# A change to a kernel

A Trainium2 kernel in raw Bass. Each change is traced through the code before it is run; then its result is given, and at the end why.

## The inputs

From the reference program:

~~~python
D_MODEL = 1024
BATCH = 1
SEQ = 128
DEPTH = 2
DEC_BATCH = 1
DEC_SEQ = 512
PAST_LEN = 256
GRID_W = 64
HEAD_DIM = 64
W_A = D_MODEL // 4
W_B = D_MODEL // 2
W_C = D_MODEL - W_A - W_B
H_A = W_A // HEAD_DIM
HD_A = HEAD_DIM
RWKV_DECAY_LORA = 64
RWKV_ICLR_LORA = 64
RWKV_GATE_LORA = 128
DECAY_SCALE = 0.606531
H_B = W_B // HEAD_DIM
DV = HEAD_DIM
DK = HEAD_DIM // 2
ROPE_PAIRS = DK // 4
ROPE_BASE = 10000.0
Q_BLOCK = 128
LRU_BW = HEAD_DIM
LRU_BLOCKS = W_C // LRU_BW
CONV_W = 4
CONV_LEFT = 2
LRU_C = 8.0
PEER_HEADS = 8
PEER_N_KEYS = 128
PEER_TOPK = 16
PEER_DQ = 256
N_EXPERTS = PEER_N_KEYS ** 2
PEER_BLOCK = 128
D_IN = 3 * W_A + 3 * W_B + 2 * W_C
SPLIT_POINTS = (W_A, 2 * W_A, 3 * W_A, 3 * W_A + W_B, 3 * W_A + 2 * W_B, 3 * W_A + 3 * W_B, 3 * W_A + 3 * W_B + W_C)
RMS_EPS = 1e-6
GN_EPS = 64e-5
kernel_name = 'hybrid_diffusion_rwkv7_diffattn_rglru_peer_step'
~~~

The reference program's inputs, by name, type and shape:

~~~text
x_prompt: float32 [1, 128, 1024]
x_sample: float32 [1, 512, 1024]
c: float32 [1, 1024]
cache_k: float32 [1, 2, 8, 256, 64]
cache_v: float32 [1, 2, 8, 256, 64]
state_rwkv: float32 [1, 2, 2, 4, 64, 64]
state_lru: float32 [1, 2, 2, 256]
c_ctx: float32 [1024]
mod_w: float32 [2, 1024, 6144]
mod_b: float32 [2, 6144]
norm1_g: float32 [2, 1024]
norm2_g: float32 [2, 1024]
w_in: float32 [2, 1024, 2816]
w_out: float32 [2, 1024, 1024]
rwkv_w0: float32 [2, 2, 256]
rwkv_wA: float32 [2, 2, 1024, 64]
rwkv_wB: float32 [2, 2, 64, 256]
rwkv_a0: float32 [2, 2, 256]
rwkv_aA: float32 [2, 2, 1024, 64]
rwkv_aB: float32 [2, 2, 64, 256]
rwkv_gA: float32 [2, 1024, 128]
rwkv_gB: float32 [2, 128, 256]
rwkv_kk: float32 [2, 256]
rwkv_ka: float32 [2, 256]
rwkv_rk: float32 [2, 4, 64]
rwkv_ln_g: float32 [2, 256]
diff_lq1: float32 [2, 32]
diff_lk1: float32 [2, 32]
diff_lq2: float32 [2, 32]
diff_lk2: float32 [2, 32]
diff_subln_g: float32 [2, 64]
lru_conv_w: float32 [2, 4, 256]
lru_conv_b: float32 [2, 256]
lru_wa: float32 [2, 2, 4, 64, 64]
lru_ba: float32 [2, 2, 256]
lru_wx: float32 [2, 2, 4, 64, 64]
lru_bx: float32 [2, 2, 256]
lru_lambda: float32 [2, 2, 256]
peer_wq: float32 [2, 1024, 2048]
peer_keys: float32 [2, 8, 2, 128, 128]
peer_u: float32 [2, 16384, 1024]
peer_v: float32 [2, 16384, 1024]
final_norm_g: float32 [1024]
~~~

## The kernel

This version passes the check below. Parts that the changes do not touch are left out, as marked.

~~~python
import itertools
from contextlib import ExitStack
import numpy as np
import concourse.bass as bass
from concourse import mybir
F32 = mybir.dt.float32
U32 = mybir.dt.uint32
F32R = mybir.dt.float32r
BF16 = mybir.dt.bfloat16
ALU = mybir.AluOpType
ACT = mybir.ActivationFunctionType
AX = mybir.AxisListType
P = 128
D = 1024
DEPTH = 2
NS = 512
NPR = 128
NT = NS + NPR
TILES = NT // P
PAST = 256
GRID_W = 64
KC = D // P
HD = 64
# ... lines 24 to 30 left out
CH = 64
PH = 8
TOPK = 16
NKEY = 128
# ... lines 35 to 60 left out
        self.eng, self.sem, self.n = eng, sem, 0
# ... lines 62 to 73 left out
        self.nc, self.ctx, self.dram = nc, ctx, dram
        self.sems = []
        self.n = 0
    def sem(self, name):
        s = self.phase.enter_context(self.nc.semaphore(name))
        self.sems.append(s)
        return s
# ... lines 81 to 87 left out
            def _(pool):
                for x in self.gathers:
                    pool.dma_reset(range(x.num, x.num + 1))
                for a in runs:
                    b = a
                    while b in nums:
                        b += 1
                    pool.sem_clear(range(a, b))
        self.phase.close()
    def sb(self, st, name, shape, dt=F32):
        self.n += 1
        return st.enter_context(self.nc.sbuf_tensor(f"{name}_{self.n}", shape, dt))
class LayerVectors:
    def __init__(self, g, l):
        self.g, self.l = g, l
        self.loaded, self.done, self.ex, self.sp, self.lam_exp = (
            g.sem(x) for x in ("vectors_loaded", "lambda_steps", "lambda_exps", "softplus_steps", "lru_lambda_exp"))
# ... lines 105 to 108 left out
    def load(self, sync):
        sync.dma_start(self.g.vec[:, :], self.g.dram["vecs"][self.l]).then_inc(self.loaded, 16)
    def shifts(self, ve):
        g = self.g
        self.c = Counter(ve, self.done)
        ve.wait_ge(self.loaded, 16)
# ... lines 115 to 121 left out
    def exps(self, act):
        g, nc = self.g, self.g.nc
        act.wait_ge(self.loaded, 16)
# ... lines 125 to 129 left out
    def scalars(self, ve):
        g, c, v = self.g, self.c, self.v
        ve.wait_ge(self.ex, 1)
        c.then(ve.tensor_tensor(g.lam[:, 0:1], g.tiny[:, 2:3], g.tiny[:, 3:4], ALU.subtract))
        c.then(ve.tensor_tensor(g.lam[:, 0:1], g.lam[:, 0:1], v("laminit"), ALU.add))
        c.then(ve.tensor_scalar(g.lam[:, 1:2], g.lam[:, 0:1], -1.0, None, ALU.mult))
        c.then(ve.tensor_scalar(g.lam[:, 2:3], v("laminit"), -1.0, 1.0, ALU.mult, ALU.add))
        c.then(ve.tensor_tensor(g.lam[:, 3:4], g.lam[:, 2:3], v("sub"), ALU.mult))
        c.then(ve.tensor_scalar(g.omka[:, :], v("ka"), -1.0, 1.0, ALU.mult, ALU.add))
        ve.wait_ge(self.sp, 1)
        c.then(ve.tensor_scalar(g.nsp[:, :], g.nsp[:, :], -LRU_C, None, ALU.mult))
def split3(pe, out, lhs, rhs, start=True, stop=True):
    pe.matmul(out, lhs[1], rhs[0], start=start, stop=False)
    pe.matmul(out, lhs[0], rhs[1], start=False, stop=False)
# ... lines 144 to 232 stand in the diff
NLATE = NM - NEARLY
MG = 32
MC = P // MG
class Modulation:
    def __init__(self, g, st, weights, out, n, ring, name="mod"):
        self.g, self.weights, self.out, self.n = g, weights, out, n
        self.R = ring
        self.ring = g.sb(st, "mod_ring", [P, ring, MC, MP])
        self.rows = g.sb(st, "mod_rows", [P, 2, MP])
        self.w_in = [g.sem(f"{name}_w_loaded{i}") for i in range(ring)]
        self.used, self.row, self.turned, self.taken = (
            g.sem(f"{name}_{x}") for x in ("halves_used", "row_taken", "transposed", "columns_taken"))
    def load(self, sync, pieces):
        for i in pieces:
            for n in (2 * i, 2 * i + 1):
# ... lines 248 to 250 left out
                sync.dma_start(self.ring[:, n % self.R, :, :], self.weights(i)[:, kc:kc + MC, :]).then_inc(self.w_in[n % self.R], 16)
    def sums(self, pe, i):
        if i >= 2:
            pe.wait_ge(self.row, i - 1)
        for half in range(2):
            n = 2 * i + half
            pe.wait_ge(self.w_in[n % self.R], 16 * (n // self.R + 1))
# ... lines 258 to 261 left out
    def turn(self, pe, i):
        pe.wait_ge(self.row, i + 1)
        if i >= 1:
            pe.wait_ge(self.taken, i)
        for c in range(MP // P):
            mm = pe.matmul(self.g.ps[:, 7, 2 * c:2 * c + 2], self.rows[:, i % 2, c * P:(c + 1) * P], self.g.groups[:, :],
                           start=True, stop=True)
        mm.then_inc(self.turned, 1)
    def take_row(self, act, i):
# ... lines 271 to 273 left out
        self.g.nc.scalar.activation(self.rows[:, i % 2, :], self.g.ps[:, 5 + i % 2, :], ACT.Copy).then_inc(self.row, 1)
# ... lines 275 to 288 left out
def first_mod_stage(g):
    nc, d = g.nc, g.dram
    loaded, silu, padded, grouped = (g.sem(f"cond_{x}") for x in ("loaded", "silu", "padded", "groups_ready"))
# ... lines 292 to 294 left out
        def _(sync):
            sync.dma_start(g.keep[:, :], d["consts"][:, 0:NKEEP]).then_inc(loaded, 16)
            sync.dma_start(g.cond[:, :, :], d["cond"]).then_inc(loaded, 16)
            mod.load(sync, range(DEPTH * NEARLY))
            sync.dma_start(g.xT[:, :, :], d["x"]).then_inc(loaded, 16)
            sync.wait_ge(loaded, 48)
        @block.vector
        def _(ve):
            ve.memset(g.scond[:, :, :], 0.0).then_inc(padded, 1)
            ve.wait_ge(loaded, 32)
            ve.tensor_reduce(g.groups[:, :], g.ident.rearrange("p (j m) -> p m j", m=MG)[:, 0:2, :], AX.X, ALU.add).then_inc(grouped, 1)
        @block.scalar
        def _(act):
            act.wait_ge(loaded, 32)
            act.wait_ge(padded, 1)
            nc.scalar.activation(g.scond[:, :, 0:2], g.cond[:, :, :], ACT.Silu).then_inc(silu, 1)
            for i in range(DEPTH * NEARLY + 1):
                mod.on_scalar(act, i)
        @block.tensor
        def _(pe):
            pe.wait_ge(silu, 1)
            pe.wait_ge(grouped, 1)
            for i in range(DEPTH * NEARLY + 1):
                mod.on_tensor(pe, i)
def mod_shifts(g, c, products, first, n, norm):
    v, ve = g.v, c.eng
    c.then(ve.tensor_tensor(g.modT[:, first:first + n, :], products,
                            v("mod_b", first, first + n).unsqueeze(2).broadcast_to([P, n, 2]), ALU.add))
    i, name, part = norm
    c.then(ve.tensor_scalar(g.gain[:, i, :, :], g.modT[:, part * KC:(part + 1) * KC, :], 1.0, None, ALU.add))
    c.then(ve.tensor_tensor(g.gain[:, i, :, :], g.gain[:, i, :, :], v(name).unsqueeze(2).broadcast_to([P, KC, 2]), ALU.mult))
def norm_programs(g, st, name, out, gain, shift, squares, low=None, kept=None, roots=None, chunks=None):
# ... lines 327 to 331 left out
    raw = (lambda kc: out[:, kc, :]) if low is None else (lambda kc: t[:, kc % 3, :]) if kept is None else (lambda kc: kept[:, kc, :])
    def scalar_first(act):
        for kc in range(KC):
            nc.scalar.activation(squares[:, kc, :], g.xT[:, kc, :], ACT.Square).then_inc(sq_ready, 1)
    def scalar(act):
# ... lines 337 to 340 left out
        for kc in range(KC):
# ... lines 342 to 346 left out
            if low is not None:
                act.wait_ge(normed, 2 * kc + 1)
                nc.scalar.activation(out[:, kc, :], raw(kc), ACT.Copy).then_inc(normed, 1)
    def tensor(pe):
        for kc in range(KC):
# ... lines 352 to 355 left out
    def vector(ve):
        c = Counter(ve, steps)
        ve.wait_ge(sum_ready, KC)
        c.did(ve.tensor_scalar(rs[:, 0, :], g.flat[:, 0:NT], 1.0 / D, RMS_EPS, ALU.mult, ALU.add))
        ve.wait_ge(r_ready, 1)
        def lower(kc):
            ve.wait_ge(normed, 2 * kc + 2)
            ve.tensor_tensor(low[:, kc, :], raw(kc), out[:, kc, :].bitcast(F32), ALU.subtract).then_inc(lowed, 1)
        for kc in range(KC):
            if low is not None and kept is None and kc >= 3:
                ve.wait_ge(lowed, kc - 2)
            ve.tensor_tensor(raw(kc), g.xT[:, kc, :], rs[:, 0, :], ALU.mult).then_inc(scaled, 1)
            if low is not None and kc >= 1:
                lower(kc - 1)
        if low is not None:
# ... lines 371 to 389 stand in the diff
VP = 2 * P
ROPE = 8
class Recurrence:
    GATE_COLUMN = (5, 7, 10, 12)
    SEQS = ((0, NS), (NS, NT))
    def __init__(self, g, st, l):
# ... lines 396 to 401 left out
        self.last = g.sb(st, "last", [P, 2, CC])
# ... lines 403 to 409 left out
    def load(self, sync):
        sync.wait_ge(self.zero, 1)
        for q in range(2):
            for half in range(2):
                sync.dma_start(self.w[half * HD:(half + 1) * HD, q, :, :, half * HD:(half + 1) * HD],
                               self.g.dram["lru_w"][self.l, q, half]).then_inc(self.wl, 16)
    def store(self, sync):
        sync.wait_ge(self.finished, 2 * CC)
        sync.dma_start(self.g.dram["new_lru"][self.l], self.last[:, :, :]).then_inc(self.out_st, 16)
# ... lines 419 to 433 left out
        for u, first in enumerate(self.GATE_COLUMN):
# ... lines 435 to 444 left out
    def on_scalar(self, act, column, taken, vectors):
        nc, v = self.g.nc, self.g.v
        sums = self.g.flat[:, 1024 * PROJ_RING:1024 * PROJ_RING + NT]
# ... lines 448 to 452 left out
        for u, first in enumerate(self.GATE_COLUMN):
# ... lines 454 to 459 left out
        for u, first in enumerate(self.GATE_COLUMN):
# ... lines 461 to 475 left out
    def a_steps_of(self, u, root):
        before = [x for x in range(4) if self.GATE_COLUMN[x] + 1 <= self.GATE_COLUMN[u] + (2 if root else 1)]
# ... lines 478 to 481 left out
        if column in (2, 3):
            ve.wait_ge(taken, column - 1)
            self.convolve(ve, k, column - 2)
        for u, first in enumerate(self.GATE_COLUMN):
# ... lines 486 to 507 left out
        for u, first in enumerate(self.GATE_COLUMN):
# ... lines 509 to 516 left out
def proj_stage(g, l):
    nc, d, R, W = g.nc, g.dram, PROJ_RING, W_RING
    NV = VTOK // VP
    w_in = [g.sem(f"proj_w_loaded{i}") for i in range(W)]
    w_hi, w_lo, ready, taken, steps = (g.sem(f"proj_{x}") for x in ("w_high", "w_low", "sums_ready", "sums_taken", "lru_steps"))
    vt_ready, vt_taken = g.sem("vtok_ready"), g.sem("vtok_taken")
    loaded, rot, cosd, sind, added = (g.sem(f"rope_{x}") for x in ("consts_loaded", "rotated", "cos_done", "sin_done", "added"))
    with ExitStack() as st, nc.Block() as block:
        tmp = g.sb(st, "ropetmp", [P, 2, 2, NS])
        norm = norm_programs(g, st, "norm1", g.h2[0], lambda kc, c: g.gain[:, 0, kc, c:c + 1],
                             lambda kc, c: g.modT[:, kc, c:c + 1], g.proj, low=g.h2[1],
                             chunks=tmp[:, :, :, :].rearrange("p a b n -> p (a b n)")[:, 0:3 * NT].rearrange("p (s n) -> p s n", n=NT))
        raw = g.sb(st, "proj_raw", [P, W, KC, P])
        hi = g.sb(st, "proj_hi", [P, W, KC, P], F32R)
        lo = g.sb(st, "proj_lo", [P, W, KC, P], F32R)
# ... lines 532 to 538 left out
        def weights(n):
            if n < NPROJ:
                return d["w_proj"][l, n]
            i = (n - NPROJ) // 2
            at = i * VP + value_slots(i)[0].index(n % W) * P
            return d["w_v"][l, :, :, at:at + P]
# ... lines 545 to 551 left out
        def _(pool):
            lru.zero_weights(pool)
            pool.wait_ge(loaded, 32)
            pool.wait_ge(taken, NPROJ)
            for c in range(ROPE):
                if c >= 2:
                    pool.wait_ge(added, c - 1)
                pool.tensor_tensor(tmp[:, 0, c % 2, :], g.proj[:, Q0 + c, 0:NS], cs[:, 0, :], ALU.mult).then_inc(cosd, 1)
        @block.sync
        def _(sync):
            vectors.load(sync)
            for n in range(NW):
                if n >= W:
                    sync.wait_ge(w_lo, n - W + 1)
                sync.dma_start(raw[:, n % W, :, :], weights(n)).then_inc(w_in[n % W], 16)
                if n == W - 1:
                    lru.load(sync)
                    at = CI["cos"][0]
                    sync.dma_start(cs[:, :, :], d["consts"][:, at:at + 2 * NS]).then_inc(loaded, 16)
                    sync.dma_start(perm[:, :], d["consts"][:, CI["perm"][0]:CI["perm"][0] + P]).then_inc(loaded, 16)
            lru.store(sync)
        @block.scalar
        def _(act):
            def high(n):
                act.wait_ge(w_in[n % W], 16 * (n // W + 1))
                slot_free(act, n)
                nc.scalar.activation(hi[:, n % W, :, :], raw[:, n % W, :, :], ACT.Copy).then_inc(w_hi, 1)
            norm["scalar_first"](act)
            for n in range(R):
                high(n)
            norm["scalar"](act)
            high(R)
            vectors.exps(act)
            for n in range(NPROJ):
                lru.on_scalar(act, n, taken, vectors)
                high(n + W)
            for n in range(NPROJ + W, NW):
                high(n)
        @block.tensor
        def _(pe):
            norm["tensor"](pe)
            def chunk(n, h, kc):
                w = (hi[:, n % W, kc, :], lo[:, n % W, kc, :])
                return split3(pe, g.ps[:, 2 * (n % R) + h, 0:H2], w, [x[:, kc, h * H2:(h + 1) * H2] for x in g.h2],
                              start=(kc == 0), stop=(kc == KC - 1))
# ... lines 597 to 620 left out
            for i in range(NV):
                pe.wait_ge(w_lo, NPROJ + 2 * i + 2)
                at = value_slots(i)[1]
                for t in range(TILES):
                    n = i * TILES + t
                    bank = n % (2 * R)
# ... lines 627 to 638 left out
        def _(ve):
            k = Counter(ve, steps)
            def low(n):
                ve.wait_ge(w_hi, n + 1)
                ve.tensor_tensor(lo[:, n % W, :, :], raw[:, n % W, :, :], hi[:, n % W, :, :].bitcast(F32), ALU.subtract).then_inc(w_lo, 1)
# ... lines 644 to 677 left out
def head_sums(g, pe, src, ready, done, n_chunks=CA, first_bank=0):
    for c in range(n_chunks):
        pe.wait_ge(ready, c + 1)
        for bank, (a, b) in enumerate(((0, NS), (NS, NT))):
# ... lines 682 to 684 left out
def rwkv_prepare(g, l, keep, mod):
    nc, d, v = g.nc, g.dram, g.v
    ar, gt, pc = keep
    loaded, first, zs, z_tk = (g.sem(f"rwkv_{x}") for x in ("lora_loaded", "lora_in", "lora_summed", "lora_taken"))
# ... lines 689 to 691 left out
    with ExitStack() as st, nc.Block() as block:
# ... lines 693 to 702 left out
        def _(sync):
            sync.dma_start(wb[:, :, :], d["rwkv_B"][l]).then_inc(loaded, 16)
            sync.dma_start(gb[:, :], d["rwkv_gB"][l]).then_inc(loaded, 16)
            sync.dma_start(sc[:, :, :], d["consts"][:, CI["scanF"][0]:CI["scanF"][0] + 2 * NT]).then_inc(loaded, 16)
            mod.load(sync, range(2))
            sync.dma_start(g.kctx[:, :, :], d["cache_k"][l]).then_inc(caches, 16)
            sync.dma_start(g.vctx[:, :, :], d["cache_v"][l]).then_inc(caches, 16)
            mod.load(sync, range(2, MODS_FIRST))
            sync.dma_start(d["new_v"][l], g.vtok[:, TILES - 1, 256:VTOK]).then_inc(out_done, 16)
            sync.dma_start(d["new_k"][l], g.proj[:, B0:B0 + CB, NS:NT]).then_inc(out_done, 16)
            sync.wait_ge(caches, 32)
            sync.wait_ge(out_done, 32)
        @block.tensor
        def _(pe):
            pe.wait_ge(loaded, 48)
            n = 0
            def sums(lhs, rhs):
# ... lines 720 to 857 left out
def attention_parts(slot):
    u, part = divmod(slot, 3)
    parts = ([("scores", u, 0), ("values", u - 3, 0)],
             [("turn", u - 2, 0)],
             [("turn", u - 2, 1)])[part]
    return [(what, i, half) for what, i, half in parts
            if 0 <= i < len(UNITS) and (what != "values" or i % 2 == 1) and (what != "turn" or half < key_halves(i))]
assert PARTS_A_SLOT * len(SLOTS) >= 3 * (len(UNITS) + 3)
def mix_stage(g, l, keep):
    nc, d = g.nc, g.dram
# ... lines 868 to 873 stand in the diff
        g.sem(x) for x in ("scores_ready", "row_max_ready", "exps_ready", "weights_ready", "second_scaled"))
    comb, t_ready = g.sem("probs_combined"), g.sem("probs_transposed")
    pt_ready, o_ready, o_taken = g.sem("probsT_ready"), g.sem("attn_out_ready"), g.sem("attn_out_taken")
    A, B, C, W, S = 0, 1, 2, 3, 4
    OUT = CA * P
    with ExitStack() as st, nc.Block() as block:
        mask = g.sb(st, "mask", [P, 2, 2 * CH])
        low = g.sb(st, "low", [P, 3, CH])
# ... lines 882 to 887 left out
        sz = g.sb(st, "sz", [P, 2, CA, P])
# ... lines 889 to 913 left out
        def half_keys(u, k):
            return slice(k * KH, (k + 1) * KH) if key_halves(u) == 2 else slice(0, P)
        @block.sync
        def _(sync):
            sync.dma_start(mask[:, :, :], d["consts"][:, CI["maskF"][0]:CI["maskF"][0] + 4 * CH]).then_inc(loaded, 16)
            sync.dma_start(low[:, :, :], d["consts"][:, CI["lowF"][0]:CI["lowF"][0] + 3 * CH]).then_inc(loaded, 16)
# ... lines 920 to 926 stand in the diff
                sync.dma_start(d["new_rwkv"][l, h], sz[rows, :, :, h * HD:(h + 1) * HD]).then_inc(stored, 16)
            sync.wait_ge(stored, 32)
        @block.tensor
        def _(pe):
            def bh(dr, c, t):
                return g.proj[:, BH0 + 2 * dr + c, t * P:(t + 1) * P]
            def kh(dr, c, t):
                return g.proj[:, KH0 + 2 * dr + c, t * P:(t + 1) * P]
            def key_pairs(dr, h, t, bank, at):
                rows = slice(h * HD, (h + 1) * HD)
# ... lines 937 to 949 left out
            def hop(name, step, added):
                ts = [tile(step, dr) for dr in range(2)]
                if name == "pairs":
# ... lines 953 to 959 left out
                    key_pairs(0, 0, ts[0], C, 0).then_inc(ready, 1)
# ... lines 961 to 1065 left out
            def turn(u, k):
                pe.wait_ge(comb, u + 1)
                if half_count(u, k) >= 2:
                    pe.wait_ge(pt_ready, half_count(u, k) - 1)
                if u >= 2:
                    pe.wait_ge(o_taken, u // 2)
                keys = half_keys(u, k)
                for j in range((keys.stop - keys.start) // P):
                    at = keys.start + j * P
                    mm = pe.transpose(g.ps[:, W, j * P:(j + 1) * P], pd[:, u % 2, at:at + P], g.ident)
                mm.then_inc(t_ready, 1)
            def values(u):
                _, t = UNITS[u]
                pe.wait_ge(pt_ready, half_count(u, key_halves(u) - 1))
                n = 1 if t == TILES - 1 else (NS + PAST) // P
                for k in range(n):
                    for v in (u - 1, u):
                        h = UNITS[v][0]
                        col = slice(256 + h * HD, 256 + (h + 1) * HD)
                        if t == TILES - 1:
                            vk = g.vtok[:, t, col]
                        elif k < NS // P:
                            vk = g.vtok[:, k, col]
                        else:
                            vk = g.vctx[:, k - NS // P, h * HD:(h + 1) * HD]
                        base = (h % 2) * HD
# ... lines 1092 to 1104 stand in the diff
                elif name == "state0":
                    fill(A)
                nx += name in XSUMS
                na += name.startswith("square")
                for part in range(PARTS_A_SLOT * slot, PARTS_A_SLOT * (slot + 1)):
                    for what, u, k in attention_parts(part):
                        if what == "scores":
# ... lines 1112 to 1114 left out
                        else:
                            turn(u, k)
        @block.scalar
        def _(act):
# ... lines 1119 to 1124 left out
            def scale_second(u):
                act.wait_ge(r_ready, u + 1)
                nc.scalar.activation(flat_probs(u, 1), flat_probs(u, 1), ACT.Copy, scale=sm[:, u % 2, 3:4]).then_inc(scaled, 1)
            def take_turned(u, k):
# ... lines 1129 to 1132 left out
                nc.scalar.activation(pt[:, u % 2, keys], g.ps[:, W, 0:keys.stop - keys.start], ACT.Copy).then_inc(pt_ready, 1)
            def take_keys(n):
                act.wait_ge(bt_ready, n)
                nc.scalar.activation(bt[:, (n - 1) % 2, :, :].rearrange("p i n -> p (i n)"), g.ps[:, (B, C)[n % 2], :], ACT.Copy).then_inc(bt_taken, 1)
            def take(slot, step, name):
                if name.startswith("square"):
                    act.wait_ge(ready, slot + 1)
                    n = int(name[6:])
                    if n == 1:
                        nc.scalar.activation(pw, by_unit(A), ACT.Copy).then_inc(bya, 1)
                        take_keys(2 * step + 2)
                    else:
                        nc.scalar.activation(pwt[:, (n + 1) % 2, :, :], by_unit(C), ACT.Copy).then_inc(bya, 1)
                elif name == "lower":
                    take_keys(2 * step + 1)
                elif name == "inverse":
                    act.wait_ge(tok_ready, step + 1)
                    nc.scalar.activation(tv[:, :, :], g.ps[:, B, :].rearrange("p (i n) -> p i n", i=2), ACT.Copy).then_inc(tok_taken, 1)
            for slot, (step, name) in enumerate(SLOTS):
                take(slot, step, name)
                for virtual in range(PARTS_A_SLOT * slot, PARTS_A_SLOT * (slot + 1)):
                    u, part = divmod(virtual, 3)
# ... lines 1155 to 1162 left out
        def _(ve):
# ... lines 1164 to 1168 left out
            def take(step, name, sums):
# ... lines 1170 to 1189 left out
                elif name in XWITH:
                    ve.wait_ge(xready, sums)
                    ve.tensor_copy(pw.rearrange("p (d h) n -> p d h n", d=2), pair_sums[:, :, :, 0, :]).then_inc(byv, 1)
                    last = ve.tensor_tensor(x.rearrange("p (d h) n -> p d h n", d=2), x.rearrange("p (d h) n -> p d h n", d=2),
# ... lines 1194 to 1198 left out
                elif name == "inverse":
                    last = ve.tensor_tensor(x, x, by_unit(C), ALU.add)
                else:
                    i = int(name[-1])
                    if name.startswith("rhs"):
                        ve.wait_ge(tok_taken, step + 1)
                        last = ve.tensor_tensor(rh[:, :], tv[:, i, :], g.ps[:, A, 0:CA * P], ALU.add)
                    elif name.startswith("sa"):
                        last = ve.tensor_copy(sa[:, :], g.ps[:, B, 0:CA * P])
                    else:
                        o.then(ve.tensor_tensor(szt[:, :, :, :].rearrange("p d c n -> p d (c n)"), sz[:, :, :, :].rearrange("p d c n -> p d (c n)"),
                                                g.ps[:, B:C + 1, 0:CA * P], ALU.add))
                        for dr in range(2):
                            ch = 2 * ts[dr] + half(i, dr)
                            for c in range(CA):
                                last = ve.scalar_tensor_tensor(sz[:, dr, c, :], szt[:, dr, c, :], pc[:, dr, c, ch:ch + 1],
# ... lines 1215 to 1217 left out
                        if i == 1:
                            for dr in range(2):
                                out = g.outT[:, 0:CA, ts[dr] * P:(ts[dr] + 1) * P]
                                o.wait()
                                last = ve.tensor_tensor(out, out, half_bank((A, B)[dr], 1), ALU.add)
# ... lines 1223 to 1228 left out
            def weights(u):
                ve.wait_ge(e_done, 2 * u + 2)
                o.then(ve.reciprocal(sm[:, u % 2, 2:4], sm[:, u % 2, 0:2]))
                ve.tensor_scalar(sm[:, u % 2, 3:4], sm[:, u % 2, 3:4], g.lam[:, 1:2], None, ALU.mult).then_inc(r_ready, 1)
            def combine(u):
# ... lines 1234 to 1236 left out
                n = flat_probs(u, 0)
                ve.scalar_tensor_tensor(pd[:, u % 2, 0:n.shape[-1]], n, sm[:, u % 2, 2:3], flat_probs(u, 1),
                                        ALU.mult, ALU.add).then_inc(comb, 1)
            def out(u):
                h, t = UNITS[u]
                ve.wait_ge(o_ready, u // 2 + 1)
# ... lines 1243 to 1249 stand in the diff
                nx += name in XSUMS
                take(step, name, nx).then_inc(xsum if name in XWITH else byv, 1)
                if step == TILES - 1 and name == "state1":
                    ve.wait_ge(byv, slot + 1)
                    ve.sem_inc(final, 1)
                for virtual in range(PARTS_A_SLOT * slot, PARTS_A_SLOT * (slot + 1)):
                    u, part = divmod(virtual, 3)
                    if part == 0 and 0 <= u - 1 < len(UNITS):
                        weights(u - 1)
                    if part <= 1 and u < len(UNITS):
                        row_max(u, part)
                    if part == 2 and 0 <= u - 1 < len(UNITS):
# ... lines 1262 to 1265 left out
def mix_finish(g, l, keep):
    nc, v = g.nc, g.v
    ar, gt, pc = keep
    sq, sums, taken, logs, roots, bonus, steps, late = (
        g.sem(f"tail_{x}") for x in ("squared", "summed", "taken", "logs", "roots", "bonus_in", "steps", "mod_late_steps"))
    MEANS, SQUARES, BONUS = 0, CA, CA + CB + CA
    with ExitStack() as st, nc.Block() as block:
# ... lines 1273 to 1277 left out
        def _(sync):
            mod.load(sync, range(NLATE - MODS_FIRST))
        @block.tensor
        def _(pe):
            def sum_heads(n, src):
                if n >= 2:
                    pe.wait_ge(taken, n - 1)
                for bank, (a, b) in enumerate(((0, NS), (NS, NT))):
                    mm = pe.matmul(g.ps[:, 2 * (n % 2) + bank, 0:b - a], g.bones, src[:, a:b], start=True, stop=True)
                mm.then_inc(sums, 1)
# ... lines 1288 to 1298 left out
        def _(act):
            for c in range(CB):
                nc.scalar.activation(s[:, c, :], g.outT[:, CA + c, :], ACT.Square).then_inc(sq, 1)
            for c in range(CA):
                act.wait_ge(taken, MEANS + c + 1)
                nc.scalar.activation(s[:, CB + c, :], g.outT[:, c, :], ACT.Square).then_inc(sq, 1)
            for c in range(CB + CA):
                act.wait_ge(taken, SQUARES + c + 1)
                nc.scalar.activation(s[:, c, :], s[:, c, :], ACT.Ln).then_inc(logs, 1)
            for c in range(CB + CA):
                act.wait_ge(logs, c + 1)
                nc.scalar.activation(s[:, c, :], s[:, c, :], ACT.Exp, scale=-0.5).then_inc(roots, 1)
            for i in range(mod.n + 1):
                mod.on_scalar(act, i)
        @block.vector
        def _(ve):
            k = Counter(ve, steps)
            for c in range(CA):
                ve.wait_ge(sums, MEANS + c + 1)
                ve.scalar_tensor_tensor(g.outT[:, c, :], flat(MEANS + c), -1.0 / HD, g.outT[:, c, :], ALU.mult, ALU.add).then_inc(taken, 1)
# ... lines 1319 to 1321 left out
            for c in range(CB + CA):
                ve.wait_ge(sums, SQUARES + c + 1)
                ve.tensor_scalar(s[:, c, :], flat(SQUARES + c), 1.0 / HD, SUB_EPS if c < CB else GN_EPS, ALU.mult, ALU.add).then_inc(taken, 1)
            for c in range(CA):
                ve.wait_ge(sums, BONUS + c + 1)
                ve.tensor_tensor(bo[:, c, :], flat(BONUS + c), g.proj[:, V0 + c, :], ALU.mult).then_inc(taken, 1)
            for c in range(CB):
                ve.wait_ge(roots, c + 1)
                k.did(ve.scalar_tensor_tensor(g.outT[:, CA + c, :], g.outT[:, CA + c, :], g.lam[:, 3:4], s[:, c, :],
                                              ALU.mult, ALU.mult))
            ve.wait_ge(taken, BONUS + CA)
            for c in range(CA):
                ve.wait_ge(roots, CB + c + 1)
                k.did(ve.scalar_tensor_tensor(g.outT[:, c, :], g.outT[:, c, :], v("lng", c, c + 1), s[:, CB + c, :], ALU.mult, ALU.mult))
            k.wait()
            for c in range(CA):
                k.did(ve.tensor_tensor(g.outT[:, c, :], g.outT[:, c, :], bo[:, c, :], ALU.add))
            k.wait()
            for c in range(CA):
                k.did(ve.tensor_tensor(g.outT[:, c, :], g.outT[:, c, :], gt[:, c, :], ALU.mult))
# ... lines 1342 to 1353 stand in the diff
IN_SELECT = 52
U_RING = 4
SPARSE = 2
ND = NT - SPARSE * P
ORDER = [*range(TILES - SPARSE, TILES), *range(TILES - SPARSE)]
class HiddenAhead:
# ... lines 1360 to 1366 left out
    def load(self, sync, n, slot, first=False):
        if not first:
            sync.wait_ge(self.h_ready, n - U_RING + 1)
        sync.dma_start(self.u[:, slot, :, :], self.g.dram["peer_u"][self.l, n]).then_inc(self.u_in[slot], 16)
    def products(self, pe, slot, bank, chunks):
        for kc in chunks:
            mm = pe.matmul(self.g.ps[:, bank, 0:ND], self.u[:, slot, kc, :], self.x[:, kc, 0:ND], start=(kc == 0), stop=(kc == KC - 1))
        return mm
    def hidden(self, pe, n, times, first=False):
# ... lines 1376 to 1382 left out
    def gelu_to_spill(self, act, n, slot, times, first=False):
# ... lines 1384 to 1386 left out
    def spill(self, sync, n, slot):
        sync.wait_ge(self.h_taken, n + 1)
        sync.dma_start(self.g.dram["hidden"][:, bass.ds(n, 1), :], self.hh[:, slot, :].unsqueeze(1)).then_inc(self.spilled[slot], 16)
class Gathered:
    def __init__(self, g, st):
        self.rows = [g.sb(st, "rows", [P, P], U32) for _ in range(SPARSE)]
# ... lines 1393 to 1400 left out
        rows = bass.IndirectOffsetOnAxis(self.rows[x][:, slot:slot + 1], 0)
# ... lines 1402 to 1404 left out
Q_RING = 4
# ... lines 1406 to 1432 left out
def select_stage(g, l, h, v16, i16, sel, hid, own):
    nc, d = g.nc, g.dram
    NC = 2 * PH
    w_in = [g.sem(f"query_w_loaded{i}") for i in range(Q_RING)]
    ready, taken = g.sem("query_sums_ready"), g.sem("query_columns_taken")
# ... lines 1438 to 1452 left out
    with ExitStack() as st, nc.Block() as block:
        norm = norm_programs(g, st, "norm2", h, lambda kc, c: g.gain[:, 1, kc, c:c + 1],
                             lambda kc, c: g.modT[:, 3 * KC + kc, c:c + 1], h, roots=sel[:, 0:2, :])
        raw = g.sb(st, "query_raw", [P, Q_RING, KC, P])
# ... lines 1457 to 1459 left out
        s2 = g.sb(st, "s2", [P, 2, TILES - SPARSE, NKEY])
# ... lines 1461 to 1467 left out
        hi = g.sb(st, "hi", [P, 2, PH, TOPK], U32)
# ... lines 1469 to 1492 left out
        def _(pool):
            pool.wait_ge(listed, 1)
            for m in range(DOTS_AHEAD):
                if m >= SELECT_RING:
                    pool.wait_ge(used, m - SELECT_RING + 1)
                own.gather(pool, d["peer_u_rows"], 0, m, ring[:, m % SELECT_RING, :]).then_inc(row_in[m % SELECT_RING], 16)
        @block.tensor
        def _(pe):
            def chunk(i, kc):
                return pe.matmul(g.ps[:, SUMS + i % 2, 0:width(i)], raw[:, i % Q_RING, kc, :], h[:, kc, tokens_of(i)],
                                 start=(kc == 0), stop=(kc == KC - 1))
            def column(i):
                pe.wait_ge(w_in[i % Q_RING], 16 * (i // Q_RING + 1))
                pe.wait_ge(taken, i - 1)
                for kc in range(KC):
                    mm = chunk(i, kc)
                mm.then_inc(ready, 1)
# ... lines 1510 to 1554 left out
        def _(act):
            def take(i):
                act.wait_ge(ready, i + 1)
                if i >= 2:
                    act.wait_ge(sc_ready, i - 1)
                nc.scalar.activation(q[:, i % 2, 0:width(i)], g.ps[:, SUMS + i % 2, 0:width(i)], ACT.Copy).then_inc(taken, 1)
# ... lines 1561 to 1730 left out
GT_N = 32
TG = ND // GT_N
GB = 4
NG = NKEY // GB
H2 = NT // 2
# ... lines 1736 to 1770 left out
def gates_stage(g, l, sel, hid, store, head):
    nc, d = g.nc, g.dram
    b_ready, a_ready, mm_ready, taken = (g.sem(f"gate_{x}") for x in ("b_onehots", "a_onehots", "products", "taken"))
    a_eq, a_act, steps = g.sem("gate_a_equal"), g.sem("gate_a_by_scalar"), g.sem("gate_steps")
    N0 = IN_SELECT
    with ExitStack() as st, nc.Block() as block:
        iota = g.sb(st, "iota_tokens", [P, NKEY, DUO], BF16)
        s16 = g.sb(st, "sel16", [P, 2 + PARTS, ND], BF16)
        rest = g.sb(st, "rest", [P, 2, ND])
# ... lines 1780 to 1870 left out
        def _(sync):
            def tile(t, q, i, last):
                if not (last and q >= 2):
                    hid.load(sync, t + (N0 + U_RING), q)
                hid.spill(sync, t + N0, q % 2)
                sync.wait_ge(taken, t * NO + (NO + 1))
                sync.dma_start(d["gates"][:, :, bass.ds(t, 1), :],
                               stage[:, q % 2, :, :].rearrange("p (g b) n -> p g (b n)", b=GB).unsqueeze(2)).then_inc(store[q % 2], 16)
            for j in range(2):
                head.load_v(sync, 0, j)
            turns(sync, tile)
        @block.gpsimd
        def _(pool):
            for m in range(RING):
                head.gather(pool, m)
def experts_stage(g, l, hid, gates_stored, own, sel, head):
# ... lines 1887 to 1892 left out
    v_hi, v_lo, weighed, w_hi, w_lo, added = (
# ... lines 1894 to 1897 left out
    with ExitStack() as st, nc.Block() as block:
        gw = sel[:, :, :].rearrange("p a n -> p (a n)")[:, 0:TG * GB * GT_N].rearrange("p (t b n) -> p t b n", t=TG, b=GB)
        x2 = [g.sb(st, f"x{x}", [P, KC, ND], F32R) for x in ("hi", "lo")]
        u2 = [g.sb(st, f"u{x}", [P, 2, KC, P], F32R) for x in ("hi", "lo")]
        v2 = [g.sb(st, f"v{x}", [P, GB, D], F32R) for x in ("hi", "lo")]
        w2 = [g.sb(st, f"w{x}", [P, GB, ND], F32R) for x in ("hi", "lo")]
# ... lines 1904 to 1912 left out
        def _(pool):
            for m in range(RING, ROWS):
                pool.wait_ge(used, m - RING + 1)
                head.gather(pool, m)
        @block.sync
        def _(sync):
# ... lines 1919 to 1926 left out
            def turn(i, spilled, more):
# ... lines 1928 to 1954 left out
        def _(pe):
# ... lines 1956 to 1970 left out
            def turn(i, first=False, last=False):
                for b in range(2):
                    hidden(i, b)
                for j in range(GB):
                    output(i, j, first and j == 0, last and j == GB - 1)
# ... lines 1976 to 1981 left out
        def _(act):
# ... lines 1983 to 1994 left out
            def w_high(i, j):
# ... lines 1996 to 1998 left out
            def turn(i, last):
                for j in (2, 3):
                    v_high(i, j)
                    hid.gelu(act, i * 2 + (AHEAD + j - 2), j - 2).then_inc(hid.h_taken, 1)
                    w_high(i, j)
                if not last:
                    for b in range(2):
                        u_high(i + 1, b)
                    for j in range(2):
                        v_high(i + 1, j)
                    for j in range(2):
                        w_high(i + 1, j)
# ... lines 2011 to 2034 left out
        def _(ve):
# ... lines 2036 to 2053 left out
            def w_low(i, j):
# ... lines 2055 to 2076 left out
            def turn(i, last):
# ... lines 2078 to 2133 left out
def fold_stage(g, acc):
# ... lines 2135 to 2137 left out
    with ExitStack() as st, nc.Block() as block:
        y = g.sb(st, "y", [P, TILES - SPARSE, D])
        @block.scalar
        def _(act):
            for t in range(TILES - SPARSE):
                nc.scalar.activation(y[:, t, :], g.flat[:, 1024 * (t + 1):1024 * (t + 2)], ACT.Copy).then_inc(moved, 1)
        @block.tensor
        def _(pe):
            for n, t in enumerate(tiles):
                if n >= 4:
                    pe.wait_ge(tk, n - 3)
                if n:
                    pe.wait_ge(moved, min(n, TILES - SPARSE))
                for kc in range(KC):
                    at = 1024 * (n % 4) + kc * P
                    src = (y[:, t, :] if t < TILES - SPARSE else acc[:, t - (TILES - SPARSE), :])[:, kc * P:(kc + 1) * P]
                    mm = pe.transpose(g.flat[:, at:at + P], src, g.ident)
                mm.then_inc(tr, 1)
        @block.vector
        def _(ve):
            for n, t in enumerate(tiles):
                ve.wait_ge(tr, n + 1)
                c = int(t == TILES - 1)
                for kc in range(KC):
                    at = 1024 * (n % 4) + kc * P
                    x = g.xT[:, kc, t * P:(t + 1) * P]
                    i = ve.scalar_tensor_tensor(x, g.flat[:, at:at + P], g.modT[:, 5 * KC + kc, c:c + 1], x, ALU.mult, ALU.add)
                i.then_inc(tk, 1)
def build(nc, dram):
    ctx = ExitStack()
    with ctx:
        g = Program(nc, ctx, dram)
        g.ps = ctx.enter_context(nc.psum_tensor("ps", [P, 8, 512], F32))
        g.flat = g.ps[:, :, :].rearrange("p b n -> p (b n)")
        g.xT = g.sb(ctx, "xT", [P, KC, NT])
# ... lines 2173 to 2183 left out
        g.modT = g.sb(ctx, "modT", [P, 6 * KC, 2])
# ... lines 2185 to 2191 left out
        with nc.Fori(0, DEPTH) as l:
            g.begin()
            with ExitStack() as s1:
                g.proj = g.sb(s1, "proj", [P, NPROJ + 1, NT])
                g.vtok = g.sb(s1, "vtok", [P, TILES, VTOK])
                with ExitStack() as s2:
                    g.h2 = [g.sb(s2, f"h{x}", [P, KC, NT], F32R) for x in ("hi", "lo")]
                    proj_stage(g, l)
                g.outT = g.sb(s1, "outT", [P, KC, NT])
                with ExitStack() as s2:
                    g.kctx = g.sb(s2, "kctx", [P, CB, PAST])
                    g.vctx = g.sb(s2, "vctx", [P, PAST // P, 512])
                    keep = (g.sb(s2, "ar", [P, 2, CA, TILES, 2, P]), g.sb(s2, "gt", [P, CA, NT]), g.sb(s2, "pc", [P, 2, CA, NT // CH]))
                    with ExitStack() as s3:
                        mod = Modulation(g, s3, lambda i: dram["mod_late"][l, i], g.modL, MODS_FIRST, 4)
# ... lines 2207 to 2216 stand in the diff
                h = g.sb(s1, "h", [P, KC, NT])
                hid = HiddenAhead(g, s1, l, h)
                own = Gathered(g, s1)
                sel = g.sb(s1, "sel", [P, 3, NT])
                with ExitStack() as s3:
                    v16 = g.sb(s3, "v16", [P, TILES, 2 * PH, TOPK])
# ... lines 2223 to 2231 left out
        with ExitStack() as s1:
# ... lines 2233 to 2236 left out
                def _(act):
                    final["scalar_first"](act)
                    final["scalar"](act)
                block.tensor(final["tensor"])
                block.vector(final["vector"])
            with nc.Block() as block:
                @block.sync
                def _(sync):
                    sync.dma_start(dram["y"], out[:, :, :]).then_inc(y_out, 16)
                    sync.wait_ge(y_out, 16)
# ... lines 2247 to 2270 left out
def kernel(**inputs):
# ... lines 2272 to 2275 left out
    def chunks(x):
# ... lines 2277 to 2326 left out
    dram = {k: nc.dram_tensor(k, a.shape, F32, kind="ExternalInput").ap() for k, a in arrays.items()}
# ... lines 2328 to 2331 left out
    for k, s in outs.items():
        dram[k] = nc.dram_tensor(k, s, F32, kind="ExternalOutput").ap()
    dram["gates"] = nc.dram_tensor("gates", (P, NG, TG, GB * GT_N), F32, kind="Internal").ap()
    dram["hidden"] = nc.dram_tensor("hidden", (P, AHEAD, ND), F32, kind="Internal").ap()
# ... lines 2336 to 2345 left out
~~~

## The check

Each version is built for the chip and then run in the instruction-level simulator with its race detector on. The run must end, and the outputs must be finite and agree with the reference within bounds. A version can fail by a data race, a semaphore race, a deadlock, NaN or inf, wrong values, a read of memory that it has not written, or a refusal by the build. The simulator fills memory that was never written with NaN and refuses most reads of bytes that still belong to an earlier tile.

## Change 1, to the kernel above

~~~diff
--- before.py
+++ after.py
@@ -144,89 +144,32 @@
     return pe.matmul(out, lhs[0], rhs[0], start=False, stop=stop)
 def halves(ap):
     return ap.rearrange("p (h n) -> p h n", n=H2)
-def gemm(g, name, weights, n_out, R, SR, rhs, take, source, prefetch=None):
-    nc = g.nc
-    w_in = [g.sem(f"{name}_w_loaded{i}") for i in range(R)]
-    w_hi, w_lo, ready, taken = (g.sem(f"{name}_{x}") for x in ("w_high", "w_low", "sums_ready", "sums_taken"))
+def out_product(g, weights, src, take):
+    nc, R = g.nc, 4
+    w_in = [g.sem(f"wout_loaded{oc}") for oc in range(KC)]
+    ready, taken = g.sem("wout_sums_ready"), g.sem("wout_sums_taken")
     with ExitStack() as st, nc.Block() as block:
-        before = source(st)
-        raw = g.sb(st, f"{name}_raw", [P, R, KC, P])
-        hi = g.sb(st, f"{name}_hi", [P, SR, KC, P], F32R)
-        lo = g.sb(st, f"{name}_lo", [P, SR, KC, P], F32R)
+        raw = g.sb(st, "wout_raw", [P, KC, KC, P])
         @block.sync
         def _(sync):
-            sync.sem_inc(w_lo, R)
-            if prefetch is not None:
-                prefetch(sync)
-            with sync.Fori(0, n_out // R) as i:
-                for j in range(R):
-                    sync.wait_ge(w_lo, i * R + (j + 1))
-                    sync.dma_start(raw[:, j, :, :], weights(i * R + j)).then_inc(w_in[j], 16)
-        @block.scalar
-        def _(act):
-            act.sem_inc(ready, SR)
-            def high(i, j):
-                i, j = i + j // R, j % R
-                act.wait_ge(w_in[j], i * 16 + 16)
-                act.wait_ge(ready, i * R + (j + 1))
-                nc.scalar.activation(hi[:, j % SR, :, :], raw[:, j, :, :], ACT.Copy).then_inc(w_hi, 1)
-            before["scalar_first"](act)
-            for j in range(SR):
-                high(0, j)
-            before["scalar"](act)
-            with act.Fori(0, n_out // R - 1) as i:
-                for j in range(R):
-                    high(i, j + SR)
-            for j in range(R - SR):
-                high(n_out // R - 1, j + SR)
+            for oc in range(KC):
+                sync.dma_start(raw[:, oc, :, :], weights(oc)).then_inc(w_in[oc], 16)
         @block.tensor
         def _(pe):
-            before["tensor"](pe)
-            def chunk(j, h, kc):
-                w = (hi[:, j % SR, kc, :], lo[:, j % SR, kc, :])
-                return split3(pe, g.ps[:, 2 * j + h, 0:H2], w, [x[:, kc, h * H2:(h + 1) * H2] for x in rhs],
-                              start=(kc == 0), stop=(kc == KC - 1))
-            def column(i, j):
-                pe.wait_ge(w_lo, i * R + (j + 1 + R))
-                pe.wait_ge(taken, i * R + (j + 1))
-                for h in range(2):
+            for oc in range(KC):
+                pe.wait_ge(w_in[oc], 16)
+                if oc >= R:
+                    pe.wait_ge(taken, oc - R + 1)
+                for bank, (a, b) in enumerate(((0, NS), (NS, NT))):
                     for kc in range(KC):
-                        mm = chunk(j, h, kc)
+                        mm = pe.matmul(g.ps[:, 2 * (oc % R) + bank, 0:b - a], raw[:, oc, kc, :], src[:, kc, a:b],
+                                       start=(kc == 0), stop=(kc == KC - 1))
                 mm.then_inc(ready, 1)
-            pe.wait_ge(w_lo, SR + R)
-            for kc in range(KC):
-                pe.wait_ge(before["chunk_low"], kc + 1)
-                for j in range(SR):
-                    for h in range(2):
-                        mm = chunk(j, h, kc)
-                    if kc == KC - 1:
-                        mm.then_inc(ready, 1)
-            for j in range(SR, R):
-                column(0, j)
-            with pe.Fori(0, n_out // R - 1) as i:
-                for j in range(R):
-                    column(i + 1, j)
         @block.vector
         def _(ve):
-            ve.sem_inc(taken, R)
-            def low(i, j):
-                i, j = i + j // R, j % R
-                ve.wait_ge(w_hi, i * R + (j + 1))
-                s = j % SR
-                ve.tensor_tensor(lo[:, s, :, :], raw[:, j, :, :], hi[:, s, :, :].bitcast(F32), ALU.subtract).then_inc(w_lo, 1)
-            def turn(i, last):
-                for j in range(R):
-                    ve.wait_ge(ready, i * R + (j + 1 + SR))
-                    take(ve, i * R + j, g.ps[:, 2 * j:2 * j + 2, 0:H2]).then_inc(taken, 1)
-                    if not (last and j + SR >= R):
-                        low(i, j + SR)
-            before["vector_first"](ve)
-            for j in range(SR):
-                low(0, j)
-            before["vector"](ve)
-            with ve.Fori(0, n_out // R - 1) as i:
-                turn(i, False)
-            turn(n_out // R - 1, True)
+            for oc in range(KC):
+                ve.wait_ge(ready, oc + 1)
+                take(ve, oc, 2 * (oc % R)).then_inc(taken, 1)
 MP = 512
 NM = 6 * D // MP
 NEARLY = 2 * D // MP
@@ -371,19 +314,6 @@
             lower(KC - 1)
     return {"scalar_first": scalar_first, "scalar": scalar, "tensor": tensor, "vector_first": lambda ve: None, "vector": vector,
             "chunk_low": lowed, "chunk": normed}
-def split_programs(g, name, src, hi, lo):
-    nc = g.nc
-    high, low = g.sem(f"{name}_high"), g.sem(f"{name}_low")
-    def highs(act, chunks):
-        for kc in chunks:
-            nc.scalar.activation(hi[:, kc, :], src[:, kc, :], ACT.Copy).then_inc(high, 1)
-    def lows(ve, chunks):
-        for kc in chunks:
-            ve.wait_ge(high, kc + 1)
-            ve.tensor_tensor(lo[:, kc, :], src[:, kc, :], hi[:, kc, :].bitcast(F32), ALU.subtract).then_inc(low, 1)
-    first, rest = range(KC // 2), range(KC // 2, KC)
-    return {"scalar_first": lambda act: highs(act, first), "scalar": lambda act: highs(act, rest), "tensor": lambda pe: None,
-            "vector_first": lambda ve: lows(ve, first), "vector": lambda ve: lows(ve, rest), "chunk_low": low}
 PROJ_ORDER = [*range(X0, X0 + 4), LW, LA, LG, *range(R0, Q0 + 2), *range(Q0 + 2, X0)]
 PROJ_RING = 3
 W_RING = 4
@@ -868,6 +798,7 @@
     ar, gt, pc = keep
     ready, byv, bya, xready, xsum = (g.sem(x) for x in ("products_ready", "by_vector", "by_scalar", "inverse_products", "inverse_sums"))
     loaded, zeroed, stored, own, final = (g.sem(f"scan_{x}") for x in ("loaded", "zeroed", "stored", "steps", "final_states"))
+    state_in = g.sem("scan_state_loaded")
     bt_ready, bt_taken, tok_ready, tok_taken = (
         g.sem(x) for x in ("keys_turned", "turned_keys_taken", "token_products", "token_products_taken"))
     s_ready, m_ready, e_done, r_ready, scaled = (
@@ -920,7 +851,7 @@
             sync.wait_ge(zeroed, 1)
             for h in range(2):
                 rows = slice(h * HD, (h + 1) * HD)
-                sync.dma_start(sz[rows, :, :, h * HD:(h + 1) * HD], d["state_rwkv"][l, h]).then_inc(loaded, 16)
+                sync.dma_start(sz[rows, :, :, h * HD:(h + 1) * HD], d["state_rwkv"][l, h]).then_inc(state_in, 16)
             sync.wait_ge(final, 1)
             for h in range(2):
                 rows = slice(h * HD, (h + 1) * HD)
@@ -1092,13 +1023,14 @@
                         mm = pe.matmul(g.ps[base:base + HD, W, KH:KH + P], vk, pt[:, v % 2, k * P:(k + 1) * P],
                                        start=(k == 0), stop=(k == n - 1), skip_group_check=True)
                 mm.then_inc(o_ready, 1)
-            pe.wait_ge(loaded, 64)
             na = nx = 0
             for slot, (step, name) in enumerate(SLOTS):
                 if slot:
                     pe.wait_ge(byv, slot)
                 if na:
                     pe.wait_ge(bya, na)
+                if (step, name) == (0, "rhs0"):
+                    pe.wait_ge(state_in, 32)
                 hop(name, step, nx)
                 if name in ("rhs0", "rhs1", "sa0", "sa1"):
                     fill(C)
@@ -1243,7 +1175,7 @@
                 ve.tensor_copy(g.outT[:, CA + h // 2, t * P:(t + 1) * P], g.ps[:, W, KH:KH + P]).then_inc(o_taken, 1)
             ve.memset(sz[:, :, :, :], 0.0).then_inc(zeroed, 1)
             o.then(ve.memset(g.outT[:, 0:CA, :], 0.0))
-            ve.wait_ge(loaded, 64)
+            ve.wait_ge(loaded, 32)
             nx = 0
             for slot, (step, name) in enumerate(SLOTS):
                 ve.wait_ge(ready, slot + 1)
@@ -1342,12 +1274,10 @@
             ve.wait_ge(mod.taken, mod.n)
             mod_shifts(g, Counter(ve, late), g.modL[:, :, :], 2 * KC, 4 * KC, (1, "n2", 4))
 def residual_take(g, part):
-    def take(ve, oc, sums):
-        for a, b in ((0, H2), (H2, NS), (NS, NT)):
-            c, h = int(a >= NS), a // H2
-            x = g.xT[:, bass.ds(oc, 1), a:b]
-            i = ve.scalar_tensor_tensor(x, sums[:, h:h + 1, a - h * H2:b - h * H2], g.modT[:, bass.ds(part * KC + oc, 1), c], x,
-                                        ALU.mult, ALU.add)
+    def take(ve, oc, bank):
+        for c, (a, b) in enumerate(((0, NS), (NS, NT))):
+            x = g.xT[:, oc, a:b]
+            i = ve.scalar_tensor_tensor(x, g.ps[:, bank + c, 0:b - a], g.modT[:, part * KC + oc, c:c + 1], x, ALU.mult, ALU.add)
         return i
     return take
 AHEAD = 64
@@ -2207,10 +2137,7 @@
                         rwkv_prepare(g, l, keep, mod)
                     mix_stage(g, l, keep)
                     mix_finish(g, l, keep)
-                with ExitStack() as s2:
-                    out2 = [g.sb(s2, f"out{x}", [P, KC, NT], F32R) for x in ("hi", "lo")]
-                    gemm(g, "wout", lambda oc: dram["w_out"][l, oc], KC, 4, 2, out2, residual_take(g, 2),
-                         lambda st: split_programs(g, "out", g.outT, *out2))
+                out_product(g, lambda oc: dram["w_out"][l, oc], g.outT, residual_take(g, 2))
             g.end()
             g.begin()
             with ExitStack() as s1:
~~~

### Trace

1. Hunks in the diff's order.
- `gemm` is replaced by `out_product`: SBUF `raw` [128, 8, 8, 128] F32, semaphores `w_in[0..7]`, `ready`, `taken`, all eight PSUM banks, plain F32 matmuls.
- `split_programs` is deleted.
- `mix_stage` gains the semaphore `state_in`.
- The two state loads into `sz` now increment `state_in` instead of `loaded`.
- The tensor queue loses `pe.wait_ge(loaded, 64)` and gains `pe.wait_ge(state_in, 32)` before the hop (0, "rhs0").
- The vector queue waits `loaded` at 32 instead of 64.
- `residual_take` takes a bank number and uses two column ranges, 0..512 and 512..640.
- The call site drops `out2` and calls `out_product` on `g.outT`.

2. Space and semaphores. `raw` takes 8·8·128·4 = 32 KiB a partition. Removed are `out2` (2·8·640·4 = 40 KiB), the old raw (16 KiB) and hi and lo (8 KiB each). SBUF use shrinks. The old stage made 4 + 4 semaphores and `split_programs` two more, ten in all; `out_product` makes 8 + 2 = 10. `state_in` adds one to the phase. The phase total cannot be formed from the printed lines.

3. Weight loads. `sync.dma_start(raw[:, oc, :, :], weights(oc)).then_inc(w_in[oc], 16)` runs for oc = 0..7. Each slot is written once and each semaphore receives one DMA. `pe.wait_ge(w_in[oc], 16)` therefore sees a full completion, as the Trainium skill's DMA page demands (only the full 16 means that all data landed). The destination [128, 8, 128] has the shape the old load had, and `d["w_proj"][l, n]` shows the same register-plus-integer index. No slot is reused, so no wait guards a refill. Every byte of `raw` that is read was written by its own DMA.

4. Matmul operands. The stationary operand is `raw[:, oc, kc, :]`, 128 by 128 F32; the moving operand is `src[:, kc, a:b]`, 512 or 128 columns of F32. An output of 512 fp32 is exactly one 2 KiB bank, within the limit on the Trainium skill's PSUM page. Both are fp32, as `sum_heads` also uses. Orientation: the old code had `hi[:, j % SR, kc, :]` as lhs with the same weight layout, so the result is the same product without the split. Precision does not fall.

5. Bank cycling. For oc = 0: banks 0 and 1. oc = 1: 2, 3. oc = 3: 6, 7. oc = 4 returns to 0, 1 after `taken` ≥ 1. oc = 7 uses 6, 7 after `taken` ≥ 4. `taken` reaches 1 when the second instruction of take 0 completes, which is the read of bank 1. Could the read of bank 0, issued just before, still be running? ScalarE and VectorE queues are strict FIFO per the Trainium skill's PSUM page, and the passing `fold_stage` puts one increment after eight such reads in the same way. The collision is closed. Each bank opens with its own `start=True`, so no group clears another's bits.

6. `ready`. The increment sits on the last matmul of bank 1, kc = 7. Matmuls complete in program order, so bank 0 is complete too. The vector waits oc + 1: 1 first, 5 in the middle, 8 last. Eight increments come. The tensor queue's last need is `taken` = 4, given by take 3, whose need is `ready` = 4. No cycle.

7. `residual_take`. `x = g.xT[:, oc, a:b]` is [128, 512] or [128, 128]; in0 is `g.ps[:, bank + c, 0:b - a]` with equal shape; the scalar is `g.modT[:, part * KC + oc, c:c + 1]`, [128, 1]. One tensor input is in PSUM, one in SBUF, which is legal. Column c = 0 covers tokens 0..511 and c = 1 the rest, as before, when H2 = 320 forced a third cut. With part 2, the modT index runs 16..23, written by `mod_shifts(..., 2 * KC, 4 * KC, ...)` in `mix_finish`, an earlier block. `g.outT` is also finished in that earlier block. Updating `xT` in place touches disjoint columns per instruction.

8. Leftover uses of `gemm` or `split_programs`: the only printed call is the one replaced. Left-out lines might hold others; nothing printed suggests it. `"chunk_low"` in `norm_programs` stays as an unused key.

9. The vector wait in `mix_stage`. `loaded` now receives only the mask and low loads, 32 in all, and the vector waits 32. Both must land, so a partial count cannot satisfy it. Another queue still waiting for 64 would hang; the printed scalar lines show no such wait, though the first lines of that queue are left out.

10. The tensor queue's lost wait. Can slot 0 read something a DMA still writes? The printed part of "pairs" uses `key_pairs`, built on `kh`, a slice of `g.proj`, and on `ar`, a tile of `keep`. From slot 1 on, `byv` ≥ slot is required, and the vector incremented it only after `loaded` ≥ 32. Thus any later tensor read of mask or low is ordered as well.

11. First reads of `sz`. Writers: `ve.memset(sz...)` increments `zeroed`; sync waits for it, then issues two DMAs into `state_in`, giving 32. The first tensor use should be the state product of "rhs0", whose bank A the vector adds in `rh = tv + ps[A]`. The hop bodies after "pairs" are left out, so this rests on names and on bank A serving `by_unit(A)` earlier. The wait at (0, "rhs0") stands before that hop and sees both DMAs, and the memset through them.

12. Does the vector read `sz` with no wait of its own now? Its first read is in "state0", after `ve.wait_ge(ready, slot + 1)`. That `ready` count includes the increment of a hop issued after `state_in` ≥ 32 on the tensor queue, so the order is carried across. The vector's update of `sz`, through `szt`, follows the same chain. The final store waits `final`, unchanged.

13. Could the new wait deadlock? State DMAs need only `zeroed`, given by the vector's first instruction before any wait on the tensor queue. No cycle.

14. Weighing. No fault stands on the printed lines. The riskiest new access is the vector's read of `sz` in "state0" without a direct wait; `ve.wait_ge(ready, slot + 1)` after `pe.wait_ge(state_in, 32)` closes it. The residual doubt is an earlier tensor read of `sz`, or a wait for 64 on another queue, in left-out lines. The forecast is a pass.

Verdict before the run: it passes the check (chance of passing: 90 in 100).

### Result

The version passed the check. It also gave the right result on a Trainium2 chip.

## Why change 1 passed

A near version failed with a semaphore race:

~~~text
SemaphoreRace: PE (I-7381) waits for semaphore $215 wout_loaded0 >= 16, which can be met by SP (I-7342) (incremented it to 16) and also by SP (I-7362) (incremented it to 32): on hardware the wait may pass after either.
~~~

From that version to this one:

~~~diff
--- before.py
+++ after.py
@@ -147,5 +147,5 @@
 def out_product(g, weights, src, take):
     nc, R = g.nc, 4
-    w_in = [g.sem(f"wout_loaded{i}") for i in range(R)]
+    w_in = [g.sem(f"wout_loaded{oc}") for oc in range(KC)]
     ready, taken = g.sem("wout_sums_ready"), g.sem("wout_sums_taken")
     with ExitStack() as st, nc.Block() as block:
@@ -154,9 +154,9 @@
         def _(sync):
             for oc in range(KC):
-                sync.dma_start(raw[:, oc, :, :], weights(oc)).then_inc(w_in[oc % R], 16)
+                sync.dma_start(raw[:, oc, :, :], weights(oc)).then_inc(w_in[oc], 16)
         @block.tensor
         def _(pe):
             for oc in range(KC):
-                pe.wait_ge(w_in[oc % R], 16 * (oc // R + 1))
+                pe.wait_ge(w_in[oc], 16)
                 if oc >= R:
                     pe.wait_ge(taken, oc - R + 1)
~~~

The easiest place to break was the link between a weight load and the product that reads it. In `out_product`, `sync` issues all eight loads with no wait between them, so all may be in flight together. Here `w_in` has `KC` = 8 semaphores, each raised by exactly one load through `.then_inc(w_in[oc], 16)`, and `pe.wait_ge(w_in[oc], 16)` can be met only when that load has landed.

The near version made four semaphores and raised `w_in[oc % R]`. Loads 0 and 4 shared `wout_loaded0`, with nothing ordering them. The message says that PE (I-7381) waits for that semaphore to reach 16, and that SP (I-7342) or SP (I-7362) can meet the wait. These are likely the loads for oc = 0 and oc = 4. Separate slots in `raw` do not help, because the count cannot tell which load supplied it.

The deciding rule comes from the message, and the Trainium skill's DMA page agrees: a DMA adds its 16 in parts from engines that finish independently, so two DMAs in flight on one semaphore can fill each other's count. By that page the near version could, on a chip, read weights that have not yet landed; no chip run of it is shown.

The trace in hindsight. Step 3 decided it: "Each slot is written once and each semaphore receives one DMA." It is right, and it is the line that the near version's failure bears out. Step 8 calls `"chunk_low"` an unused key without support: `proj_stage` still builds `norm` with `low=g.h2[1]`, and the tensor lines that may wait on that key (597 to 620) are left out. The recounts agree: 32 KiB for `raw`, ten semaphores on each side in step 2, `taken` of 4 at the last product, and `modT` columns 16 to 23.

Steps 8 to 12 rested partly on left-out lines: further uses of `gemm`, the scalar queue's opening, the bodies of `key_pairs` and of the hops, and the first reads of `sz`. The pass settles for this version the doubts about an unordered read and about a wait left at 64. The chip run adds a right result there, not a proof of every order.

To carry over. When a ring of loads is flattened so that all are issued without waits, check that no two loads in flight raise the same semaphore, unless every wait on it counts them all. Separate buffers alone do not make a count say which load has landed.
